# A change to a kernel

A Trainium2 kernel in Tile. Each change is traced through the code before it is run; then its result is given, and at the end why.

## The inputs

From the reference program:

~~~python
D_MODEL = 1024
BATCH = 1
SEQ = 1024
DEPTH = 2
CHUNK = 64
N_EVEN = (DEPTH + 1) // 2
N_ODD = DEPTH // 2
NORM_EPS = 1e-6
RW_WIDTH = D_MODEL // 2
RW_HEAD = 64
RW_HEADS = RW_WIDTH // RW_HEAD
RW_DECAY_LORA = 64
RW_AAA_LORA = 64
RW_GATE_LORA = 128
RW_COLS = 3 * RW_WIDTH + RW_DECAY_LORA + RW_AAA_LORA + RW_GATE_LORA
RW_LN_EPS = 64e-5
MB_WIDTH = D_MODEL // 2
MB_HEAD = 64
MB_HEADS = MB_WIDTH // MB_HEAD
MB_GROUPS = 2
MB_STATE = 128
MB_CONV = 4
MB_CONV_CH = MB_WIDTH + 2 * MB_GROUPS * MB_STATE
MB_COLS = MB_WIDTH + MB_CONV_CH + MB_HEADS
MB_NORM_EPS = 1e-5
EVEN_COLS = RW_COLS + MB_COLS
EVEN_OUT = RW_WIDTH + MB_WIDTH
ML_HEADS = 8
ML_V_WIDTH = D_MODEL
ML_QK_WIDTH = D_MODEL // 2
ML_DV = ML_V_WIDTH // ML_HEADS
ML_DQK = ML_QK_WIDTH // ML_HEADS
ML_GATE_CAP = 15.0
ODD_COLS = 2 * ML_QK_WIDTH + 2 * ML_V_WIDTH + 2 * ML_HEADS
N_MEM = 256
XA_HEADS = 4
XA_HEAD = D_MODEL // XA_HEADS
D_FF = 4 * D_MODEL
kernel_name = 'hybrid_rwkv7_mamba2_mlstm_trunk'
~~~

The reference program's inputs, by name, type and shape:

~~~text
x: float32 [1, 1024, 1024]
mem: float32 [1, 256, 1024]
norm_mix_pre: float32 [2, 1024]
norm_mix_post: float32 [2, 1024]
norm_xa_pre: float32 [2, 1024]
norm_xa_post: float32 [2, 1024]
norm_mem: float32 [2, 1024]
norm_ff_pre: float32 [2, 1024]
norm_ff_post: float32 [2, 1024]
xa_wq: float32 [2, 1024, 1024]
xa_wk: float32 [2, 1024, 1024]
xa_wv: float32 [2, 1024, 1024]
xa_wo: float32 [2, 1024, 1024]
ff_up: float32 [2, 1024, 4096]
ff_down: float32 [2, 4096, 1024]
ev_w_in: float32 [1, 1024, 3336]
ev_w_out: float32 [1, 1024, 1024]
rw_mu: float32 [1, 1792]
rw_w0: float32 [1, 512]
rw_w2: float32 [1, 64, 512]
rw_a0: float32 [1, 512]
rw_a2: float32 [1, 64, 512]
rw_g2: float32 [1, 128, 512]
rw_k_k: float32 [1, 512]
rw_k_a: float32 [1, 512]
rw_r_k: float32 [1, 8, 64]
rw_ln_w: float32 [1, 512]
rw_ln_b: float32 [1, 512]
mb_conv_w: float32 [1, 4, 1024]
mb_conv_b: float32 [1, 1024]
mb_dt_bias: float32 [1, 8]
mb_A_log: float32 [1, 8]
mb_D: float32 [1, 8]
mb_norm_w: float32 [1, 512]
ml_w_in: float32 [1, 1024, 3088]
ml_w_out: float32 [1, 1024, 1024]
ml_b_gates: float32 [1, 16]
ml_norm_w: float32 [1, 1024]
~~~

## The kernel

This version passes the check below. Parts that the changes do not touch are left out, as marked.

~~~python
import math
from contextlib import ExitStack
import numpy as np
import concourse.bass as bass
import concourse.tile as tile
from concourse import mybir
from concourse._compat import with_exitstack
F32 = mybir.dt.float32
F32R = mybir.dt.float32r
AF = mybir.ActivationFunctionType
ALU = mybir.AluOpType
P = 128
T = 1024
D = 1024
NT = T // P
NK = D // P
CH = 64
NCH = T // CH
# ... lines 19 to 27 left out
def const_table():
# ... lines 29 to 41 left out
    c[:, C_I64:C_I64 + CH] = s[:, None] == t[None, :]
# ... lines 43 to 61 stand in the diff
        self.pc = self.cp.tile([P, Q_N], F32, name="pc")
        nc.sync.dma_start(self.pc[:], A["pcols"])
        self.nh = self.cp.tile([P, 8], F32, name="nh")
        nc.gpsimd.memset(self.nh[:], -0.5)
        self.ident = self.ct[:, C_ID:C_ID + P]
        self.bones = self.ct[:, C_ONE:C_ONE + P]
    def n(self, s):
# ... lines 69 to 138 stand in the diff
        self.tick()
    def split(self, hi, lo, src):
        self.nc.scalar.activation(hi, src, AF.Copy)
        self.nc.vector.tensor_tensor(lo, src, hi.bitcast(F32), ALU.subtract)
# ... lines 143 to 163 left out
        def get(i):
            while len(got) <= min(i + ahead, len(specs) - 1):
                s = specs[len(got)]
                got.append(self.weights(**s) if isinstance(s, dict) else self.weights(s))
            w, got[i] = got[i], None
            return w
        return get
    def fm_half(self, ps, w, xt, h):
        sl = slice(512 * h, 512 * h + 512)
# ... lines 173 to 197 left out
        self.nc.scalar.activation(junk, src, AF.Square, accum_out=ss[:])
        return self.rstd(ss[:], n, NORM_EPS)
    def gain(self, row):
        g = self.ed.tile([P, D], F32, name=self.n("gain"), tag="gain", bufs=2)
# ... lines 202 to 210 left out
    def prenorm(self, x, gain, xn=None):
        if xn is None:
            xn = self.ed.tile([P, D], F32, name=self.n("xn"), tag="xn")[:]
        r = self.rms(x[:], xn)
        self.nc.vector.scalar_tensor_tensor(xn, x[:], r[:], gain[:], ALU.mult, ALU.mult)
        return xn
    def postnorm(self, ps, xsrc, xdst, gain, y=None):
        nc = self.nc
        xo = self.ed.tile([P, D], F32, name=self.n("xo"), tag="xo")
# ... lines 220 to 225 left out
        nc.sync.dma_start(xdst, xo[:])
        return xo
    def load_norm(self, src, gain, tiles, cond, free, done):
        yield cond
# ... lines 230 to 243 stand in the diff
        nc, A = self.nc, self.A
        p1, p2 = pools
        g = self.gain(A["norm_mem"][l])
        mh, ml = [p1.tile([P, NK, 256], F32R, name=self.n(s), tag=s) for s in ("mh", "ml")]
        done = [0]
        for mt in range(2):
            sl = slice(128 * mt, 128 * mt + 128)
            self.bg(self.load_norm(A["mem"][0, sl, :], g, lambda sl=sl: (mh[:, :, sl], ml[:, :, sl]), lambda: 0.0, lambda: True, done))
# ... lines 252 to 260 stand in the diff
        for i in range(2):
            ps = [self.psd() for _ in range(2)]
# ... lines 263 to 269 left out
            th, tl = [p1.tile([P, NK, 256], F32R, name=self.n(s), tag=f"{s}{i}") for s in ("th", "tl")]
            for mt in range(2):
                kv = p2.tile([P, D], F32, name=self.n("kv"), tag="kv")
                sc = 1.0 if i else 1.0 / 16
                if mt:
                    nc.scalar.activation(kv[:], ps[mt][:], AF.Copy, scale=sc)
# ... lines 276 to 282 stand in the diff
            self.until(lambda: cnt[1] >= 2 * i + 2)
            for h in range(4):
                w = [ws(16 + 8 * i + 2 * h), ws(17 + 8 * i + 2 * h)]
                for mt in range(2):
# ... lines 287 to 293 left out
                    if i:
                        o = p2.tile([P, 2, 1024], F32R, name=self.n("mo"), tag="mo")
                        self.split(o[:, 0, :], o[:, 1, :], ps[:])
                        nc.sync.dma_start(VP[2 * h + mt], o[:].bitcast(F32))
                    else:
# ... lines 299 to 311 stand in the diff
        nc.vector.scalar_tensor_tensor(out[:, 1:], ps[:, :T - 1], self.pc[:, Q_MU + col:Q_MU + col + 1], out[:, 1:], ALU.mult, ALU.add)
    def newton(self, x, y, u, eng=None):
# ... lines 314 to 318 left out
    def rw_pair(self, p, km, rm, vm, lora, wa, rm64, pool, pt, S):
        nc, pc = self.nc, self.pc
        mul, add = ALU.mult, ALU.add
# ... lines 322 to 329 stand in the diff
                ps = self.psm()
                self.mm(ps[:], wa[rows, 128 * p:128 * p + 128], lora[rows, sl])
                nc.scalar.activation(dst[:, sl], ps[:], AF.Sigmoid, bias=col(q))
        nc.scalar.activation(sq[:], km[:], AF.Square, scale=col(Q_KK))
        L = nt("xo")
        v3 = lambda x: x.rearrange("p (c t) -> p c t", t=CH)
# ... lines 336 to 342 stand in the diff
            nc.vector.tensor_scalar(sq[:, sl], ps[:], 1e-24, None, ALU.max)
        y = nt("xn")
        u = pt.tile([P, T], F32, name=self.n("u"), tag="tmp")
        nc.scalar.activation(y[:], sq[:], AF.Ln)
        nc.scalar.activation(y[:], y[:], AF.Exp, scale=-0.5)
        ar = pool.tile([P, 2, T], F32, name=self.n("ar"), tag="ar")
        eP = ar[:, 1, :]
        nc.scalar.activation(eP, L[:], AF.Exp, scale=-CDEC)
# ... lines 351 to 363 stand in the diff
        nc.gpsimd.tensor_tensor(eP, rm[:], eP, mul)
# ... lines 365 to 371 stand in the diff
        self.km_free[0] += 1
        D4 = S["FM"]
        for i, x in enumerate((bt, kt, ar[:, 0, :], vm)):
# ... lines 375 to 377 left out
        st = [pool.tile([P, NCH, 2, CH], F32, name=self.n(s), tag=s) for s in ("bk", "av")]
        for i, s in enumerate(st):
            for j in range(2):
# ... lines 381 to 387 stand in the diff
            self.mm(ps[:], rkw[:], k2[:, sl])
            nc.vector.tensor_tensor(bv[:, sl], ps[:], vm[:, sl], mul)
        self.vm_free[0] += 1
        nc.sync.dma_start(S["BV"][:, :, p, :].rearrange("w p t -> p w t"), bv[:].rearrange("p (w t) -> p w t", t=P))
# ... lines 392 to 398 stand in the diff
                    s = slice(CH * j, CH * j + CH)
                    cc = 4 * g + c
                    self.mm(pss[j][:, P * c:P * c + P], st[0][s, cc].rearrange("p a t -> p (a t)"), ar[s, :, CH * cc:CH * cc + CH])
            AB = pt.tile([P, 2, 4, P], F32, name=self.n("AB"), tag="tmp")
# ... lines 403 to 411 left out
                nc.sync.dma_start(S["TM"][i, cg, :, p, :].rearrange("c p t -> p c t"), tm[:])
        self.rw_done[0] += 1
    def rw_inverse(self, q, pool, pt, S):
        nc = self.nc
        yield lambda: 0.0 if self.rw_done[0] >= 2 * q + 2 else None
        B = 32
        As = pool.tile([P, B, B], F32, name=self.n("As"), tag="As")
        for a in range(2):
            for j in range(2):
                src = S["ABK"][:, CH * j:CH * j + CH, 2 * q + a, j, :]
                r0 = 64 * a + 32 * j
                for b in range(2):
# ... lines 424 to 430 stand in the diff
            if i < 8 and i % 4 == 1 or i >= 8:
                pr = pt.tile([P, B, B], F32, name=self.n("pr"), tag="tmp")
            pv = pr[:, :i, :i]
# ... lines 434 to 440 stand in the diff
                for j in range(2):
                    r0 = 64 * a + 32 * j
                    for b in range(2):
# ... lines 444 to 450 stand in the diff
        w, x = divmod(c, 2)
        cs = slice(CH * x, CH * x + CH)
        NB = 2
# ... lines 454 to 460 stand in the diff
            self.yw = pool.tile([P, 4, P], F32, name=self.n("yw"), tag="yw")
        ar, yw = self.ar, self.yw
        AB = pool.tile([P, 4, 2, P], F32, name=self.n("cAB"), tag="cAB")
        nc.sync.dma_start(AB[:], S["ABK"][c])
        BK = pool.tile([P, 4, 2, CH], F32, name=self.n("cBK"), tag="cBK")
        nc.sync.dma_start(BK[:].rearrange("p a j t -> p a (j t)"), S["TM"][0, c])
        UV = pool.tile([P, 4, 2, CH], F32, name=self.n("cUV"), tag="cUV")
        nc.sync.dma_start(UV[:].rearrange("p a j t -> p a (j t)"), S["TM"][1, c])
# ... lines 469 to 475 stand in the diff
        pv2 = q4(ps2[:, :256])
        for a, j, s, o in heads:
            self.mm(pv[s, a], AB[s, a, j, 0:CH], Tn[s, a])
        for a, j, s, o in heads:
            self.mm(pv2[s, a], AB[o, a, j, 0:CH], UV[o, a, j])
        X = nt("cX", 1)
# ... lines 482 to 494 stand in the diff
            ps = self.psm()
            pv = q4(ps[:, :256])
            for a, j, s, o in heads:
# ... lines 498 to 504 stand in the diff
            self.mm(pv[s, a], TT[s, a], R[s, a])
        nc.scalar.copy(UV[0:CH, :, 0, :], pv[0:CH])
        nc.vector.tensor_copy(UV[CH:, :, 1, :], pv[CH:])
        if S0 is not None:
            ps2 = self.psm()
            pv2 = q4(ps2[:, :256])
# ... lines 511 to 517 stand in the diff
            for a, j, s, o in heads:
                self.mm(pv[s, a], BK[:, a, j], UV[:, a, j])
            S1 = pool.tile([P, 4, CH], F32, name=self.n("S"), tag="S")
            pcb = self.PC[:, :, c].unsqueeze(2).broadcast_to([P, 4, CH])
            if S0 is None:
                nc.vector.tensor_tensor(S1[:], pv, pcb, mul)
            else:
# ... lines 525 to 531 stand in the diff
            self.mm(pv[s, a], UV[:, a, j], AB[:, a, j, CH:])
        if S0 is not None:
            nc.vector.tensor_tensor(yw[:, :, cs], yw[:, :, cs], pv, add)
        else:
# ... lines 536 to 547 stand in the diff
        nc.sync.dma_start(bv, S["BV"][w].rearrange("p a t -> p (a t)"))
        ps = self.psm()
# ... lines 550 to 556 stand in the diff
        nc.scalar.activation(y, sq, AF.Ln)
        nc.scalar.activation(y, y, AF.Exp, scale=-0.5)
        nc.vector.tensor_tensor(yc, yc, y, mul)
        nc.vector.tensor_tensor(y, y, y, mul)
        nc.vector.tensor_tensor(y, y, sq, mul)
        nc.vector.tensor_scalar(y, y, -0.5, 1.5, mul, add)
        nc.vector.tensor_tensor(yc, yc, y, mul)
        for a in range(4):
# ... lines 565 to 571 stand in the diff
        nc.vector.tensor_tensor(yc, yc, ps[:], mul)
        nc.sync.dma_start(S["YR"][w], yc)
        self.rp_done[0] += 1
    def yts(self, w):
        if w not in self.yt:
            self.yt[w] = [self.yp.tile([P, NK, P], F32R, name=self.n(s), tag=s) for s in ("yth", "ytl")]
            self.yt_n[w] = 0
# ... lines 579 to 585 stand in the diff
        col = lambda k: pc[:, Q_CW + 4 * i + k:Q_CW + 4 * i + k + 1]
# ... lines 587 to 618 left out
        ts = slice(P * t, P * t + P)
# ... lines 620 to 628 left out
    def mb_window(self, w, S, Db, pool):
        nc, ct = self.nc, self.ct
        mul, add, sub = ALU.mult, ALU.add, ALU.subtract
# ... lines 632 to 636 left out
        xbc = pool.tile([P, 8, P], F32, name=self.n("xbc"), tag="xbc", bufs=1)
# ... lines 638 to 640 left out
        aB = self.wr.tile([P, 8, P], F32, name=self.n("aB"), tag="wr")
        ad = S["AD"][0, :, ws]
# ... lines 643 to 649 stand in the diff
        aT = self.sm.tile([P, 2, 8], F32, name=self.n("aT"), tag="aT")
# ... lines 651 to 662 left out
        Bt = pool.tile([P, 2, P], F32, name=self.n("Bt"), tag="Bt", bufs=1)
# ... lines 664 to 667 left out
        G = self.wr.tile([P, 8, P], F32, name=self.n("G"), tag="wr")
# ... lines 669 to 675 left out
        nc.scalar.activation(ea[:, 0, :], aT[:, 0, :], AF.Exp)
        nc.vector.tensor_tensor(ea[:, 1, :], aB[:, :, P - 1], aT[:, 0, :], sub)
        nc.scalar.activation(ea[:, 1, :], ea[:, 1, :], AF.Exp)
# ... lines 679 to 685 stand in the diff
            for g in range(2):
                c = slice(256 * g, 256 * g + 256)
                self.mm(ps[:, c], Bt[:, g, :], xde[:, c])
# ... lines 689 to 712 left out
        for g in range(2):
            c = slice(256 * g, 256 * g + 256)
            nc.scalar.activation(jk[:, c], y[:, c], AF.Square, accum_out=ss[:, g:g + 1])
        r = self.rstd(ss[:], 256, MB_EPS, 2)
# ... lines 717 to 726 stand in the diff
        yt = self.yts(w)
        self.split(yt[0][:, 4:8, :], yt[1][:, 4:8, :], ps[:].rearrange("p (k t) -> p k t", t=P))
        self.split(yt[0][:, 0:4, :], yt[1][:, 0:4, :], yr[:].rearrange("p (k t) -> p k t", t=P))
# ... lines 730 to 732 left out
        ts = slice(P * w, P * w + P)
        yt = self.yt.pop(w)
# ... lines 735 to 741 left out
    def mixer0(self, xt, near, sides, prev, x_in, x_out, cond):
        nc, A, pc = self.nc, self.A, self.pc
        S = {"FM": self.scratch([4, P, 4, T]), "AR": self.scratch([NT, P, 4, 2, P]), "BV": self.scratch([NT, P, 4, P]),
             "ABK": self.scratch([NCH, P, 4, 2, P]), "TM": self.scratch([2, NCH, P, 4, P]), "T": self.scratch([2, NCH, P, 4, CH]),
# ... lines 746 to 754 stand in the diff
        pt = self.pool(near, "tmp", 2, sides[0])
# ... lines 756 to 761 left out
        sgd = pq.tile([P, T], F32, name="sgd")
# ... lines 763 to 782 left out
        lora = p1.tile([P, T], F32, name="lora")
# ... lines 784 to 795 left out
            g2 = p.tile([P, 512], F32, name="g2", bufs=1)
# ... lines 797 to 838 left out
    def mix_end(self, l, near, far, sides, pw, src, scales, x_in, x_out):
        wo = self.w8(pw)
        n = [0]
        def load():
# ... lines 843 to 856 stand in the diff
    def ml_gates(self, ps, pool, S):
        nc, pc = self.nc, self.pc
        mul, add, sub = ALU.mult, ALU.add, ALU.subtract
        nt = lambda s, n=8: pool.tile([n, T], F32, name=self.n(s), tag=s, bufs=1)
        gs = nt("gs", 40)
        bg = self.sm.tile([40, 1], F32, name=self.n("bg"), tag="bg")
# ... lines 863 to 875 left out
        rm = nt("rm")
# ... lines 877 to 900 left out
    def ml_window(self, w, S, pool):
        nc, ct = self.nc, self.ct
        mul, add = ALU.mult, ALU.add
        ws = slice(P * w, P * w + P)
        yield lambda: 0.0 if self.mw_done[0] >= w - 1 else None
        qk = pool.tile([P, 2, 4, P], F32, name=self.n("qk"), tag="qk")
        nc.sync.dma_start(qk[:], S["QK"][w])
        v1 = pool.tile([P, 8, P + 1], F32, name=self.n("v1"), tag="v1")
        nc.gpsimd.memset(v1[:, :, P:P + 1], 1.0)
        nc.sync.dma_start(v1[:, :, 0:P], S["V"][w].rearrange("p (h v) -> p h v", h=8))
        G = pool.tile([P, 8, P], F32, name=self.n("G"), tag="G")
        ap = S["G"][0, :, ws]
        nc.sync.dma_start(G[:], bass.AP(ap.tensor, ap.offset, [[0, P], [T, 8], [1, P]]))
        sib = pool.tile([P, 4, P], F32, name=self.n("sib"), tag="sib")
        for j in range(2):
            ap = S["G"][1, j:8, ws]
# ... lines 917 to 924 stand in the diff
# ... lines 925 to 931 left out
        qs = pool.tile([P, 4, P], F32, name=self.n("qs"), tag="qs", bufs=1)
# ... lines 933 to 936 left out
        for a in range(4):
            self.tr(ps[:, P * a:P * a + P], qk[:, 1, a, :])
# ... lines 939 to 945 stand in the diff
            self.mm(pss[h % 2][:, P * i:P * i + P], qk[hs(h), 1, i, :], qk[hs(h), 0, i, :])
        for g, ps in enumerate(pss):
            gv = G[:, g:8:2, :]
# ... lines 949 to 951 left out
        if w < NT - 1:
            C1 = pool.tile([P, 4, P + 1], F32, name=self.n("C"), tag="C")
            for g0, gn in ((0, 2), (2, 2)):
# ... lines 955 to 962 left out
                else:
                    for i in range(gn):
# ... lines 965 to 972 stand in the diff
# ... lines 973 to 989 left out
        for h in range(8):
            nc.scalar.activation(G[:, h, :], y[:, h, :], AF.Square, accum_out=ss[:, h:h + 1])
# ... lines 992 to 999 stand in the diff
        self.mw_done[0] += 1
    def mixer1(self, xt, near, sides, prev, x_in, x_out, cond):
        nc, A, pc = self.nc, self.A, self.pc
# ... lines 1003 to 1009 stand in the diff
        def gates(raw):
            rv = raw[:].rearrange("p (k c) -> p k c", c=P)
            nc.sync.dma_start(rv[:, :, 0:8], A["ml_g"][:, :, 0:8])
# ... lines 1013 to 1055 left out
        done, hl = [0], []
# ... lines 1057 to 1068 left out
    def xattn(self, l, near, sides, pw, xa, x_in, x_out, KP, VP):
        nc, A = self.nc, self.A
        pq, done, hl, used = xa
# ... lines 1072 to 1078 left out
        def pt(t):
# ... lines 1080 to 1091 stand in the diff
            pss = [self.psd() for t in ts]
            for k in range(NK):
                for t, ps in zip(ts, pss):
                    for hh in range(2):
                        sl = slice(512 * hh, 512 * hh + 512)
# ... lines 1097 to 1099 left out
        for t in range(NT):
# ... lines 1101 to 1112 left out
            pr.append(self.wr.tile([P, 1024], F32, name=self.n("p"), tag="wr") if t < 2 else p1.tile([P, 1024], F32, name=self.n("p"), tag=f"p{t}"))
            for h4 in range(4):
                c = slice(256 * h4, 256 * h4 + 256)
                nc.scalar.activation(pr[t][:, c], ps[:, c], AF.Exp, bias=mx[:, h4:h4 + 1], accum_out=sm[:, h4:h4 + 1])
            rs = self.sm.tile([P, 4], F32, name=self.n("rs"), tag="rs")
# ... lines 1118 to 1124 stand in the diff
        g_post = self.gain(A["norm_xa_post"][l])
        g_ff = self.gain(A["norm_ff_pre"][l])
        fin = [0]
# ... lines 1128 to 1134 stand in the diff
                sl = slice(512 * hh, 512 * hh + 512)
                for k in range(NK):
                    self.mm3(ps[:, sl], (h[:, k, :], lo[:, k, :]), (vp[k][0][:, sl], vp[k][1][:, sl]), k == 0, k == NK - 1)
            if t + 2 < NT:
# ... lines 1139 to 1145 stand in the diff
    def mlp(self, l, xt, qx, side, x_in, x_out, cond, l_next=None):
        nc, A = self.nc, self.A
        NC = 16
        KC = 4096 // NC // P
        ca, ctx = ExitStack(), ExitStack()
# ... lines 1151 to 1160 left out
        fin = [0]
# ... lines 1162 to 1179 left out
        def add(ps, t, h, c):
            sl = slice(512 * h, 512 * h + 512)
            if c == 0:
                nc.vector.tensor_copy(acc[:, t, sl], ps[:])
            else:
                nc.vector.tensor_tensor(acc[:, t, sl], ps[:], acc[:, t, sl], ALU.add)
        def finish(t):
            ts = slice(P * t, P * t + P)
            yield lambda: 0.0 if l_next is None or fin[0] >= t - 1 else None
# ... lines 1189 to 1195 stand in the diff
            wd = wds(c)
            nxt = up(c + 1)
            for t in range(NT):
# ... lines 1199 to 1206 left out
        xt_next = g_next = None
# ... lines 1208 to 1210 left out
        th = [(t, h) for t in range(NT) for h in range(2)]
# ... lines 1212 to 1228 left out
        return xt_next, lambda n=NT: fin[0] >= n, ca
    def run(self, out):
        A, nc = self.A, self.nc
        KP = [self.scratch([NK, P, 2, 1024]) for _ in range(2)]
        VP = [self.scratch([NK, P, 2, 1024]) for _ in range(2)]
        xs = [A["x"][0]] + [self.scratch([T, D]) for _ in range(5)] + [out[0]]
        near = ExitStack()
        xt = self.xtp(self.pool(near, "xt", 1, "left"))
        with ExitStack() as ctx:
            self.wb = self.pool(ctx, "wb", 4, "right")
            pools = self.pool(ctx, "mp", 1, "right"), self.pool(ctx, "mq", 2, "right")
            g = self.gain(A["norm_mix_pre"][0])
            done = [0]
            for l in range(2):
                self.memside(l, KP[l], VP[l], pools)
                if l == 0:
                    for t in range(NT):
                        ts = slice(P * t, P * t + P)
                        self.bg(self.load_norm(A["x"][0, ts, :], g, lambda ts=ts: (xt[0][:, :, ts], xt[1][:, :, ts]),
                                               lambda t=t: 0.0 if done[0] > t - 2 else None, lambda: True, done))
            self.drain()
        cond = lambda n=NT: done[0] >= n
        prev = ExitStack()
        for l in range(2):
            sides = ("left", "right")[::1 - 2 * l]
            near, pw, xa = (self.mixer0, self.mixer1)[l](xt, near, sides, prev, xs[3 * l], xs[3 * l + 1], cond)
            xt, qx, far, cond = self.xattn(l, near, sides, pw, xa, xs[3 * l + 1], xs[3 * l + 2], KP[l], VP[l])
            xt, cond, prev = self.mlp(l, xt, qx, sides[0], xs[3 * l + 2], xs[3 * l + 3], cond, 1 if l == 0 else None)
            near = far
        prev.close()
        near.close()
# ... lines 1260 to 1305 left out
~~~

## The check

Each version is built for the chip and then run in the instruction-level simulator with its race detector on. The run must end, and the outputs must be finite and agree with the reference within bounds. A version can fail by a data race, a semaphore race, a deadlock, NaN or inf, wrong values, a read of memory that it has not written, or a refusal by the build. The simulator fills memory that was never written with NaN and refuses most reads of bytes that still belong to an earlier tile. Tile gives a tile its slot at its first write; tiles of one tag take their slots in the order in which the code first writes them, while other ready work may be reordered; a deadlock over slots is found when the kernel is built.

## Change 1, to the kernel above

~~~diff
--- before.py
+++ after.py
@@ -43,19 +43,140 @@
     return c
 def row_bcast(ap, n, parts=P):
     return bass.AP(ap.tensor, ap.offset, [[0, parts], [1, n]])
+class Plan:
+    def __init__(self):
+        self.t = dict.fromkeys(("pe", "act", "dve", "pool", "sync", "swq"), 0.0)
+        self.writes, self.reads, self.base = {}, {}, {}
+        self.psum, self.dram = set(), set()
+        self.table = None
+    def span(self, ap):
+        dims = list(ap.ap)
+        lo = ap.offset
+        if ap.tensor.name not in self.dram:
+            lo %= max(dims[0][0], 1)
+            dims = dims[1:]
+        dims = [(st, c) for st, c in dims if c > 1 and st > 0]
+        hi = lo + sum(st * (c - 1) for st, c in dims) + 1
+        dims.sort(reverse=True)
+        run = 1
+        while dims and dims[-1][0] <= run:
+            st, c = dims.pop()
+            run = max(run, st * (c - 1) + run)
+        starts = [lo]
+        for st, c in dims:
+            if len(starts) * c > 64:
+                return lo, hi, None
+            starts = [x + st * i for x in starts for i in range(c)]
+        return lo, hi, (starts, run)
+    @staticmethod
+    def meet(a, b):
+        if a[0] >= b[1] or b[0] >= a[1]:
+            return False
+        if a[2] is None or b[2] is None:
+            return True
+        return any(x < y + b[2][1] and y < x + a[2][1] for x in a[2][0] for y in b[2][0])
+    def ready(self, ap):
+        w = self.writes.get(ap.tensor.name)
+        if not w:
+            return 0.0
+        m = self.span(ap)
+        return max([t for s, t in w if self.meet(s, m)], default=0.0)
+    def wrote(self, ap, t):
+        m = self.span(ap)
+        w = self.writes.setdefault(ap.tensor.name, [])
+        w[:] = [e for e in w if not (m[0] <= e[0][0] and e[0][1] <= m[1] and e[1] <= t and (m[2] is None or len(m[2][0]) == 1))][-40:]
+        w.append((m, t))
+    def last(self, name):
+        return max([self.reads.get(name, 0.0), self.base.get(name, 0.0)] + [t for _, t in self.writes.get(name, ())])
+    def run(self, key, price, ins, outs, lat=0.1):
+        t = self.t[key]
+        for x in ins:
+            t = max(t, self.ready(x) + 0.05)
+        for x in outs:
+            n = x.tensor.name
+            t = max(t, self.base.get(n, 0.0))
+            if key != "pe":
+                t = max(t, self.reads.get(n, 0.0) if n not in self.dram else 0.0)
+        t += price
+        self.t[key] = t
+        for x in ins:
+            n = x.tensor.name
+            self.reads[n] = max(self.reads.get(n, 0.0), t)
+        for x in outs:
+            self.wrote(x, t + lat)
+    def call(self, key, op, a, k):
+        aps = [x for x in a if isinstance(x, bass.AP)]
+        outs = [k["out"]] if "out" in k else [aps.pop(0)]
+        if k.get("accum_out") is not None:
+            outs.append(k["accum_out"])
+        ins = aps + [x for q, x in k.items() if isinstance(x, bass.AP) and q not in ("out", "accum_out")]
+        size = lambda x: math.prod(c for _, c in x.ap[1:])
+        n = max(size(x) for x in ins[:2] + outs[:1])
+        if op == "dma_start":
+            x = outs[0] if outs[0].tensor.name in self.dram else ins[0]
+            full = math.prod(c for _, c in x.ap)
+            occ = full * 4 / 3.4e5 * (1.0 if x.ap[-1][0] == 1 and x.ap[-1][1] >= 128 else 2.0)
+            return self.run("swq" if key == "pool" else "sync", occ, ins, outs, 2.0)
+        if key == "dve":
+            wide = sum(size(x) > 1 for x in ins) > 1 or op in ("tensor_reduce", "tensor_tensor_scan") or any(x.tensor.name in self.psum for x in ins)
+            price = 0.065 + n / (960 if wide else 1900)
+        elif key == "act":
+            price = 0.05 + n * 0.0009
+            f = a[2] if len(a) > 2 else None
+            g = "e" if f in (AF.Exp, AF.Ln) else "s" if f == AF.Sigmoid else "t" if f == AF.Tanh else None
+            if g is not None and g != self.table:
+                self.table, price = g, price + 1.3
+        else:
+            price = 0.05 + n * (0.0022 if op == "tensor_tensor" else 0.0009)
+        self.run(key, price, ins, outs)
+class Engine:
+    def __init__(self, plan, key, eng):
+        self.plan, self.key, self.eng = plan, key, eng
+    def __getattr__(self, op):
+        f = getattr(self.eng, op)
+        def call(*a, **k):
+            r = f(*a, **k)
+            self.plan.call(self.key, op, a, k)
+            return r
+        return call
+class Core:
+    def __init__(self, plan, nc):
+        self.tensor = nc.tensor
+        self.vector, self.scalar, self.gpsimd, self.sync = (
+            Engine(plan, q, e) for q, e in (("dve", nc.vector), ("act", nc.scalar), ("pool", nc.gpsimd), ("sync", nc.sync)))
+class Pool:
+    def __init__(self, plan, pool, bufs):
+        self.plan, self.pool, self.bufs, self.live = plan, pool, bufs, {}
+    def tile(self, shape, dt, name, tag=None, bufs=None):
+        k = {} if tag is None else {"tag": tag}
+        if bufs is not None:
+            k["bufs"] = bufs
+        t = self.pool.tile(shape, dt, name=name, **k)
+        n = t[:].tensor.name
+        v = self.live.setdefault(tag or name, [])
+        if len(v) >= (bufs or self.bufs):
+            v.sort(key=self.plan.last)
+            self.plan.base[n] = self.plan.last(v.pop(0))
+        v.append(n)
+        return t
+    def free(self, tag, bufs=None):
+        v = self.live.get(tag, ())
+        return 0.0 if len(v) < (bufs or self.bufs) else min(map(self.plan.last, v))
 class Trunk:
     def __init__(self, ctx, tc, A):
-        self.ctx, self.tc, self.nc, self.A = ctx, tc, tc.nc, A
+        self.plan = Plan()
+        self.clock = self.plan.t
+        self.ctx, self.tc, self.nc, self.A = ctx, tc, Core(self.plan, tc.nc), A
         nc = self.nc
         self.uid = 0
-        self.pt = 0.0
         self.streams = []
+        self.plan.dram.update(x.tensor.name for x in A.values())
         self.cp = self.pool(ctx, "const")
         self.sm = self.pool(ctx, "small", 4)
         self.ed = self.pool(ctx, "edge", 2)
         self.wr = self.pool(ctx, "wr", 2)
-        self.pd = ctx.enter_context(tc.tile_pool(name="pd", bufs=2, space=bass.MemoryType.PSUM))
-        self.pm = ctx.enter_context(tc.tile_pool(name="pm", bufs=4, space=bass.MemoryType.PSUM))
+        self.pd = Pool(self.plan, ctx.enter_context(tc.tile_pool(name="pd", bufs=2, space=bass.MemoryType.PSUM)), 2)
+        self.pm = Pool(self.plan, ctx.enter_context(tc.tile_pool(name="pm", bufs=4, space=bass.MemoryType.PSUM)), 4)
         self.dram = ctx.enter_context(tc.tile_pool(name="scratch", bufs=1, space=bass.MemoryType.DRAM))
         self.ct = self.cp.tile([P, C_N], F32, name="ct")
         nc.sync.dma_start(self.ct[:], A["consts"])
@@ -69,70 +190,79 @@
         self.uid += 1
         return f"{s}_{self.uid}"
     def pool(self, ctx, name, bufs=1, side=None):
-        return ctx.enter_context(self.tc.tile_pool(name=self.n(name), bufs=bufs, reuse_waits="tile", side=side))
+        return Pool(self.plan, ctx.enter_context(self.tc.tile_pool(name=self.n(name), bufs=bufs, reuse_waits="tile", side=side)), bufs)
     def scratch(self, shape, dt=F32):
         nm = self.n("scr")
-        return self.dram.tile(shape, dt, name=nm, tag=nm)
+        t = self.dram.tile(shape, dt, name=nm, tag=nm)
+        self.plan.dram.add(t[:].tensor.name)
+        return t
     def xtp(self, pool):
         return [pool.tile([P, NK, T], F32R, name=self.n(s), tag=s) for s in ("xth", "xtl")]
     def w8(self, pool):
         t = [pool.tile([P, 2, 1024], F32R, name=self.n("w8"), tag=f"w{k}") for k in range(NK)]
         return [(x[:, 0, :], x[:, 1, :]) for x in t]
     def psd(self):
-        return self.pd.tile([P, 1024], F32, name=self.n("pd"), tag="pd")
+        t = self.pd.tile([P, 1024], F32, name=self.n("pd"), tag="pd")
+        self.plan.psum.add(t[:].tensor.name)
+        return t
     def psm(self):
-        return self.pm.tile([P, 512], F32, name=self.n("pm"), tag="pm")
-    def bg(self, gen, lat=0.0, first=False):
-        s = [self.pt + lat, gen, self.pt]
+        t = self.pm.tile([P, 512], F32, name=self.n("pm"), tag="pm")
+        self.plan.psum.add(t[:].tensor.name)
+        return t
+    def bg(self, gen, first=False):
+        s = [lambda: 0.0, gen, self.clock["pe"]]
         if first:
             self.streams.insert(0, s)
         else:
             self.streams.append(s)
+    def ready(self, *tiles):
+        return max(self.plan.ready(x if isinstance(x, bass.AP) else x[:]) for x in tiles)
+    def idle(self, eng, lead):
+        return lambda: self.clock[eng] - lead
     def _ready(self, s):
-        r = s[0]() if callable(s[0]) else s[0]
-        return None if r is None else max(r, s[2])
+        r = s[0]()
+        return None if r is None else max(r, s[2], self.pm.free("pm"))
     def _step(self, s):
         try:
             y = next(s[1])
-            s[0] = y if callable(y) else self.pt + y
-            s[2] = self.pt
+            s[0] = y if callable(y) else lambda y=y: self.ready(*y)
+            s[2] = self.clock["pe"]
         except StopIteration:
             self.streams.remove(s)
+    def _best(self):
+        best = None
+        for s in self.streams:
+            r = self._ready(s)
+            if r is not None and (best is None or r < best[0]):
+                best = (r, s)
+        return best
     def tick(self):
-        again = True
-        while again:
-            again = False
-            for s in self.streams:
-                r = self._ready(s)
-                if r is not None and r <= self.pt:
-                    self._step(s)
-                    again = True
-                    break
+        self.fill(0.0)
+    def fill(self, t):
+        while True:
+            b = self._best()
+            if b is None or b[0] > max(t, self.clock["pe"]):
+                break
+            self._step(b[1])
     def until(self, cond):
         while not cond():
-            best = None
-            for s in self.streams:
-                r = self._ready(s)
-                if r is not None and (best is None or r < best[0]):
-                    best = (r, s)
-            assert best is not None, "streams wait for each other"
-            self.pt = max(self.pt, best[0])
-            self._step(best[1])
+            b = self._best()
+            assert b is not None, "streams wait for each other"
+            self._step(b[1])
     def drain(self):
         self.until(lambda: not self.streams)
     def mm(self, out, lhsT, rhs, start=True, stop=True):
-        n = 1
-        for _, c in rhs.ap[1:]:
-            n *= c
-        if lhsT.dtype == F32R:
-            self.pt += max(0.1225, n / 2400 + 0.003)
-        else:
-            self.pt += max(0.1, 4 * n / 2400 + 0.02)
+        n = math.prod(c for _, c in rhs.ap[1:])
+        price = max(0.1225, n / 2400 + 0.003) if lhsT.dtype == F32R else max(0.08, 4 * n / 2400 + 0.01)
+        self.plan.run("pe", price, (lhsT, rhs), (out,), 0.2)
         self.nc.tensor.matmul(out, lhsT=lhsT, rhs=rhs, start=start, stop=stop)
     def tr(self, out, in_, ident=None):
-        self.pt += 0.1225
+        self.plan.run("pe", 0.1225, (in_,), (out,), 0.2)
         self.nc.tensor.transpose(out, in_, self.ident if ident is None else ident)
     def mm3(self, out, a, b, start, stop):
+        need = max(self.ready(*a, *b), self.plan.base.get(out.tensor.name, 0.0))
+        if need > self.clock["pe"]:
+            self.fill(need)
         self.mm(out, a[0], b[0], start, False)
         self.mm(out, a[0], b[1], False, False)
         self.mm(out, a[1], b[0], False, stop)
@@ -230,14 +360,13 @@
         x = self.ed.tile([P, D], F32, name=self.n("x"), tag="xo")
         self.nc.sync.dma_start(x[:], src)
         xn = self.prenorm(x, gain)
-        yield 6.5
-        yield lambda: 0.0 if free() else None
+        yield lambda: self.ready(xn) if free() else None
         hi, lo = tiles()
         self.transpose_split(xn, hi, lo)
         done[0] += 1
-    def tail_norm(self, xo, gain, hi, lo, done, lat=5.0, xn=None):
-        xn = self.prenorm(xo, gain, xn)
-        yield lat
+    def tail_norm(self, xo, gain, hi, lo, done):
+        xn = self.prenorm(xo, gain)
+        yield (xn,)
         self.transpose_split(xn, hi, lo)
         done[0] += 1
     def memside(self, l, KP, VP, pools):
@@ -252,9 +381,8 @@
         ws = self.wstream([A[w][l, 128 * k:128 * k + 128, :] for w in ("xa_wk", "xa_wv", "xa_wqT", "xa_wo") for k in range(NK)], 2)
         ths = []
         def turn(kv, hi, lo, cnt):
+            yield (kv,)
             self.transpose_split(kv, hi, lo)
-            cnt[0] += 1
-            yield 2.0
             cnt[1] += 1
         cnt = [0, 0]
         self.until(lambda: done[0] == 2)
@@ -276,7 +404,7 @@
                 else:
                     nc.vector.tensor_scalar(kv[:], ps[mt][:], sc, None, ALU.mult)
                 sl = slice(128 * mt, 128 * mt + 128)
-                self.bg(turn(kv, th[:, :, sl], tl[:, :, sl], cnt), 3.0 + mt)
+                self.bg(turn(kv, th[:, :, sl], tl[:, :, sl], cnt))
             ths.append((th, tl))
         for i in range(2):
             th, tl = ths[i]
@@ -299,13 +427,13 @@
                         kv = p2.tile([P, D], F32, name=self.n("kv"), tag="kv")
                         nc.scalar.copy(kv[:], ps[:])
                         def store(kv, c0):
+                            yield (kv,)
                             o = p2.tile([P, 2, 1024], F32R, name=self.n("mo"), tag="mo")
                             ov = o[:].rearrange("p a (k m) -> p a k m", m=128)
                             self.transpose_split(kv, ov[:, 0], ov[:, 1])
                             for a in range(2):
                                 nc.sync.dma_start(KP[:, :, a, c0:c0 + 128].rearrange("k p m -> p k m"), ov[:, a].bitcast(F32))
-                            yield 0.0
-                        self.bg(store(kv, 256 * h + 128 * mt), 2.0)
+                        self.bg(store(kv, 256 * h + 128 * mt))
     def mix_tile(self, ps, col, out):
         nc = self.nc
         nc.scalar.activation(out, ps[:], AF.Copy, scale=self.omu[:, col:col + 1])
@@ -322,8 +450,7 @@
         col = lambda q: pc[:, q + p:q + p + 1]
         nt = lambda s: self.ed.tile([P, T], F32, name=self.n(s), tag=s)
         H = (slice(0, 512), slice(512, 1024))
-        yield lambda: 0.0 if self.rw_done[0] >= p else None
-        yield 1.5
+        yield lambda: self.ready(lora, km, rm, vm) if self.rw_done[0] >= p else None
         sg, a, sq = nt("xo"), nt("gain"), nt("xn")
         for rows, dst, q in ((slice(0, 64), sg, Q_W0), (slice(64, 128), a, Q_A0)):
             for sl in H:
@@ -336,7 +463,7 @@
         nc.vector.tensor_tensor_scan(L[:], rm64[:], sg[:], 0.0, mul, add)
         rkw = self.sm.tile([P, P], F32, name=self.n("rkw"), tag="rkw", bufs=1)
         nc.gpsimd.tensor_scalar(rkw[:], self.bones, col(Q_RK), None, mul)
-        yield 2.0
+        yield (sq, rkw)
         for sl in H:
             ps = self.psm()
             self.mm(ps[:], self.bones, sq[:, sl])
@@ -351,13 +478,13 @@
         eN = nt("gain")
         nc.scalar.activation(eN[:], L[:], AF.Exp, scale=CDEC)
         self.newton(sq[:], y[:], u[:])
-        yield 4.0
+        yield self.idle("dve", 1.0)
         kn = nt("xo")
         nc.vector.scalar_tensor_tensor(kn[:], km[:], col(Q_KK), y[:], mul, mul)
         bt = nt("xn")
         nc.vector.tensor_tensor(bt[:], kn[:], a[:], mul)
         nc.vector.tensor_tensor(bt[:], bt[:], eN[:], mul)
-        yield 3.5
+        yield self.idle("dve", 1.0)
         nc.vector.scalar_tensor_tensor(v3(ar[:, 0, :])[:, :, 1:], v3(kn[:])[:, :, 1:], -1.0, v3(eP)[:, :, 0:CH - 1], mul, mul)
         nc.gpsimd.tensor_scalar(v3(ar[:, 0, :])[:, :, 0], v3(kn[:])[:, :, 0], -1.0, None, mul)
         nc.gpsimd.tensor_copy(self.PC[:, p, :], v3(eP)[:, :, CH - 1])
@@ -365,7 +492,7 @@
         k2 = nt("xn")
         nc.scalar.activation(k2[:], a[:], AF.Identity, scale=col(Q_KA), bias=self.oka[:, p:p + 1])
         nc.vector.tensor_tensor(k2[:], k2[:], km[:], mul)
-        yield 3.5
+        yield self.idle("dve", 1.0)
         kt = nt("xo")
         nc.vector.tensor_tensor(kt[:], k2[:], eN[:], mul)
         nc.gpsimd.tensor_tensor(k2[:], k2[:], rm[:], mul)
@@ -381,7 +508,7 @@
                 rows = slice(CH * j, CH * j + CH)
                 for x in range(2):
                     nc.sync.dma_start(s[rows, :, x ^ j, :], D4[p, rows, 2 * i + x, :].rearrange("p (c t) -> p c t", t=CH))
-        yield 10.0
+        yield (*st, k2)
         bv = nt("xn")
         for sl in H:
             ps = self.psm()
@@ -392,7 +519,7 @@
         muv = self.ct[:, C_MU:C_MU + P].unsqueeze(1).broadcast_to([P, 4, P])
         for g in range(4):
             cg = slice(4 * g, 4 * g + 4)
-            yield 0.5
+            yield lambda: max(pt.free("tmp"), pool.free("tm0"), pool.free("tm1"))
             pss = [self.psm() for _ in range(2)]
             for c in range(4):
                 for j in range(2):
@@ -424,7 +551,7 @@
                     v = src[:, B * b:B * b + B, B * b:B * b + B]
                     nc.sync.dma_start(As[r0 + 16 * b:r0 + 16 * b + 16], v)
         Ts = pool.tile([P, B, B], F32, name=self.n("Ts"), tag="Ts")
-        yield 6.0
+        yield (As,)
         nc.gpsimd.memset(Ts[:], 0.0)
         nc.gpsimd.memset(Ts[:].rearrange("p i k -> p (i k)")[:, 0:B * B:B + 1], 1.0)
         for i in range(1, B):
@@ -434,7 +561,7 @@
             nc.vector.tensor_tensor(pv, Ts[:, :i, :i].rearrange("p k j -> p j k"), As[:, :i, i].unsqueeze(1).broadcast_to([P, i, i]), ALU.mult)
             nc.vector.tensor_reduce(Ts[:, i, :i], pv, mybir.AxisListType.X, ALU.add)
             if i >= 7 or i % 4 == 0:
-                yield 0.5 + 0.004 * i * i
+                yield self.idle("dve", 0.4)
         nc.vector.tensor_copy(As[:], Ts[:].rearrange("p i k -> p k i"))
         for n_, x in enumerate((Ts, As)):
             for a in range(2):
@@ -444,7 +571,6 @@
                         dst = S["T"][n_, :, CH * j + B * b:CH * j + B * b + B, 2 * q + a, B * b:B * b + B]
                         nc.sync.dma_start(dst, x[r0 + 16 * b:r0 + 16 * b + 16])
         self.inv_done[0] += 1
-        self.inv_t = self.pt + 5.0
     def rw_chunk(self, c, S, pool, sgd, g2):
         nc, ct = self.nc, self.ct
         mul, add = ALU.mult, ALU.add
@@ -454,7 +580,7 @@
         q4 = lambda v: v.rearrange("p (a t) -> p a t", a=4)
         nt = lambda s, b=None: pool.tile([P, 4, CH], F32, name=self.n(s), tag=s, bufs=b)
         heads = [(a, j, slice(CH * j, CH * j + CH), slice(CH - CH * j, 2 * CH - CH * j)) for a in range(4) for j in range(2)]
-        yield lambda: self.inv_t if self.inv_done[0] == 2 and self.ck_done[0] >= c + 1 - NB and self.rp_done[0] >= w - 1 else None
+        yield lambda: 0.0 if self.inv_done[0] == 2 and self.ck_done[0] >= c + 1 - NB and self.rp_done[0] >= w - 1 else None
         if x == 0:
             self.ar = pool.tile([P, 4, 2, P], F32, name=self.n("car"), tag="car")
             nc.sync.dma_start(self.ar[:], S["AR"][w])
@@ -469,7 +595,7 @@
         Tn, TT = nt("cT"), nt("cTT")
         nc.sync.dma_start(Tn[:], S["T"][0, c])
         nc.sync.dma_start(TT[:], S["T"][1, c])
-        yield 4.5
+        yield (AB, BK, UV, Tn, TT)
         ps = self.psm()
         pv = q4(ps[:, :256])
         ps2 = self.psm()
@@ -482,13 +608,13 @@
         nc.vector.tensor_tensor(X[:], pv, ct[:, C_LEV + 4 * CH:C_LEV + 5 * CH].unsqueeze(1).broadcast_to([P, 4, CH]), mul)
         akv = nt("akv")
         nc.scalar.copy(akv[:], pv2)
-        yield 1.0
+        yield (X,)
         ps = self.psm()
         pv = q4(ps[:, :256])
         for a, j, s, o in heads:
             self.mm(pv[s, a], X[s, a], TT[s, a])
         nc.vector.tensor_tensor(TT[:], pv, TT[:], add)
-        yield lambda: self.S_t if self.S_c == c else None
+        yield lambda: None if self.S_c != c else self.ready(TT) if self.S0 is None else self.ready(TT, self.S0)
         S0 = self.S0
         R = akv
         if S0 is not None:
@@ -498,7 +624,7 @@
                 self.mm(pv[s, a], ar[s, a, 0, cs], S0[s, a])
             R = nt("cR")
             nc.vector.tensor_tensor(R[:], pv, akv[:], add)
-            yield 0.8
+            yield (R,)
         ps = self.psm()
         pv = q4(ps[:, :256])
         for a, j, s, o in heads:
@@ -511,7 +637,7 @@
             for a, j, s, o in heads:
                 self.mm(pv2[s, a], S0[s, a], ar[s, a, 1, cs])
             nc.scalar.copy(yw[:, :, cs], pv2)
-        yield 0.8
+        yield (UV,)
         if c < NCH - 1:
             ps = self.psm()
             pv = q4(ps[:, :256])
@@ -525,7 +651,7 @@
                 tmp = nt("Stmp", 1)
                 nc.vector.tensor_tensor(tmp[:], pv, S0[:], add)
                 nc.vector.tensor_tensor(S1[:], tmp[:], pcb, mul)
-            self.S0, self.S_c, self.S_t = S1, c + 1, self.pt + 1.2
+            self.S0, self.S_c = S1, c + 1
         ps = self.psm()
         pv = q4(ps[:, :256])
         for a, j, s, o in heads:
@@ -536,12 +662,12 @@
             nc.scalar.copy(yw[:, :, cs], pv)
         self.ck_done[0] += 1
         if x == 1:
-            self.bg(self.rw_post(w, yw, S, pool, sgd, g2), 1.0)
+            self.bg(self.rw_post(w, yw, S, pool, sgd, g2))
     def rw_post(self, w, yw, S, pool, sgd, g2):
         nc, pc = self.nc, self.pc
         mul, add = ALU.mult, ALU.add
         f = lambda x: x.rearrange("p a t -> p (a t)")
-        yield lambda: 0.0 if self.rp_done[0] >= w else None
+        yield lambda: self.ready(yw) if self.rp_done[0] >= w else None
         t1 = self.ed.tile([P, 2, 512], F32, name=self.n("pt"), tag="xo")
         t2 = self.ed.tile([P, 2, 512], F32, name=self.n("pt"), tag="xn")
         yc, bv, sq, y = t1[:, 0, :], t1[:, 1, :], t2[:, 0, :], t2[:, 1, :]
@@ -550,7 +676,7 @@
         self.mm(ps[:], self.bones, f(yw[:]))
         nc.vector.scalar_tensor_tensor(yc, ps[:], -1.0 / CH, f(yw[:]), mul, add)
         nc.scalar.activation(sq, yc, AF.Square)
-        yield 2.0
+        yield (sq,)
         ps = self.psm()
         self.mm(ps[:], self.bones, sq)
         nc.vector.tensor_scalar(sq, ps[:], 1.0 / CH, RW_LN_EPS, mul, add)
@@ -565,7 +691,7 @@
             c = slice(128 * a, 128 * a + 128)
             nc.vector.tensor_scalar(yc[:, c], yc[:, c], pc[:, Q_LW + a:Q_LW + a + 1], pc[:, Q_LB + a:Q_LB + a + 1], mul, add)
         nc.gpsimd.tensor_tensor(yc, yc, bv, add)
-        yield 6.0
+        yield (yc,)
         ps = self.psm()
         for a in range(4):
             self.mm(ps[:, 128 * a:128 * a + 128], g2[:, 128 * a:128 * a + 128], sgd[:, 128 * w:128 * w + 128])
@@ -579,7 +705,6 @@
         return self.yt[w]
     def yt_part(self, w):
         self.yt_n[w] += 1
-        self.yt_t[w] = self.pt + 1.5
     def mb_conv(self, i, ps, pool, S):
         nc, pc = self.nc, self.pc
         e = pool.tile([P, T], F32, name=self.n("ce"), tag="cv")
@@ -643,7 +768,7 @@
         nc.sync.dma_start(aB[:], bass.AP(ad.tensor, ad.offset, [[0, P], [T, 8], [1, P]]))
         a8 = pool.tile([8, 2, P], F32, name=self.n("a8"), tag="a8", bufs=1)
         nc.sync.dma_start(a8[:], S["AD"][:, :, ws].rearrange("a h t -> h a t"))
-        yield 4.5
+        yield (xbc, aB, a8)
         ps = self.psm()
         for i in range(2):
             self.tr(ps[:, 8 * i:8 * i + 8], a8[:, i, :], self.ident[0:8, 0:8])
@@ -679,7 +804,7 @@
         nc.scalar.activation(ea[:, 2, :], aB[:, :, P - 1], AF.Exp)
         xde = nt("xde")
         nc.gpsimd.tensor_tensor(h8(xde[:]), h8(xdt[:]), b64(ea[:, 1, :]), mul)
-        yield 6.0
+        yield (G, xde, Bt)
         M0 = self.M0
         if w < NT - 1:
             ps = self.psm()
@@ -717,10 +842,10 @@
         for g in range(2):
             c = slice(256 * g, 256 * g + 256)
             nc.vector.tensor_scalar(y[:, c], y[:, c], r[:, g:g + 1], None, mul)
-        yield 7.0
         yield lambda: 0.0 if self.op_done[0] >= w - 1 and self.rp_done[0] > w else None
         yr = pool.tile([P, 512], F32, name=self.n("yr"), tag="yr", bufs=1)
         nc.sync.dma_start(yr[:], S["YR"][w])
+        yield (y, yr)
         ps = self.psm()
         for i in range(4):
             self.tr(ps[:, 128 * i:128 * i + 128], y[:, 128 * i:128 * i + 128])
@@ -746,9 +871,9 @@
              "YR": self.scratch([NT, P, 512]), "XBC": self.scratch([NT, P, 8, P]), "Z": self.scratch([NT, P, 512]), "AD": self.scratch([2, 8, T])}
         self.S0 = self.M0 = None
         self.km_free, self.vm_free, self.mw_s = [0], [0], [0]
-        self.S_c, self.S_t, self.inv_t = 0, 0.0, 0.0
+        self.S_c = 0
         self.rw_done, self.inv_done, self.ck_done, self.mw_done = [0], [0], [0], [0]
-        self.yt, self.yt_n, self.yt_t = {}, {}, {}
+        self.yt, self.yt_n = {}, {}
         self.rp_done, self.op_done = [0], [0]
         far = ExitStack()
         self.wb = self.pool(near, "wb", 3, sides[0])
@@ -843,14 +968,13 @@
             for k in range(NK):
                 self.weights(src[0, P * k:P * k + P, :], scale=scales[k], into=wo[k])
                 n[0] += 1
-                yield 1.2
+                yield self.idle("dve", 1.5)
         self.bg(load(), first=True)
         g = self.gain(self.A["norm_mix_post"][l])
         xa = self.xa_begin(l, near, sides, x_out)
         self.until(lambda: n[0] == NK)
         for w in range(NT):
             self.until(lambda: self.yt_n.get(w) == 1)
-            self.pt = max(self.pt, self.yt_t[w])
             self.outproj(w, wo, x_in, x_out, g)
         far.close()
         return near, pw, xa
@@ -917,8 +1041,7 @@
             nc.sync.dma_start(sib[CH * j:CH * j + CH], bass.AP(ap.tensor, ap.offset, [[0, CH], [2 * T, 4], [1, P]]))
         g3 = pool.tile([8, 3, P], F32, name=self.n("g3"), tag="g3")
         nc.sync.dma_start(g3[:], S["G"][2:5, :, ws].rearrange("a h t -> h a t"))
-        yield 5.0
-        yield lambda: 0.0 if self.mw_y[0] >= w else None
+        yield lambda: self.ready(qk, v1, G, sib, g3) if self.mw_y[0] >= w else None
         ps = self.psm()
         for i in range(3):
             self.tr(ps[:, 8 * i:8 * i + 8], g3[:, i, :], self.ident[0:8, 0:8])
@@ -939,7 +1062,7 @@
         kw = pool.tile([P, 8, CH], F32, name=self.n("kw"), tag="kw", bufs=1)
         if w < NT - 1:
             nc.vector.tensor_tensor(kw[:], ps[:].rearrange("p (h c) -> p h c", h=8), gT[:, 1, :].unsqueeze(2).broadcast_to([P, 8, CH]), mul)
-        yield 5.5
+        yield (G, kw if w < NT - 1 else G, qs if w > 0 else G)
         pss = [self.psm() for _ in range(2)]
         for h in range(8):
             i = h // 2
@@ -965,8 +1088,7 @@
                         a = g0 + i
                         nc.vector.scalar_tensor_tensor(C1[:, a, :], C0[:, a, :], sib[:, a, P - 1:P], pv[:, i, :], mul, add)
             self.C0, self.C_w = C1, w + 1
-        yield 0.5
-        yield lambda: 0.0 if self.mw_done[0] >= w and self.o_done[0] > w else None
+        yield lambda: self.ready(G) if self.mw_done[0] >= w and self.o_done[0] > w else None
         y = self.ed.tile([P, 8, P], F32, name=self.n("ly"), tag="xn")
         so = self.ed.tile([P, 8, P], F32, name=self.n("so"), tag="xo")
         nc.sync.dma_start(so[:].rearrange("p h v -> p (h v)"), S["O"][w])
@@ -992,8 +1114,7 @@
         r = self.rstd(ss[:], P, NORM_EPS, 8)
         for h in range(8):
             nc.vector.scalar_tensor_tensor(y[:, h, :], y[:, h, :], r[:, h:h + 1], so[:, h, :], mul, mul)
-        yield 12.0
-        yield lambda: 0.0 if self.op_done[0] >= w - 1 else None
+        yield lambda: self.ready(y) if self.op_done[0] >= w - 1 else None
         yt = self.yts(w)
         self.transpose_split(y[:].rearrange("p h v -> p (h v)"), yt[0], yt[1])
         self.yt_part(w)
@@ -1003,7 +1124,7 @@
         S = {"QK": self.scratch([NT, P, 2, 4, P]), "V": self.scratch([NT, P, D]), "O": self.scratch([NT, P, D]), "G": self.scratch([5, 8, T])}
         self.C0, self.C_w = None, 0
         self.mw_done, self.mw_y, self.o_done = [0], [0], [0]
-        self.yt, self.yt_n, self.yt_t = {}, {}, {}
+        self.yt, self.yt_n = {}, {}
         self.rp_done, self.op_done = [0], [0]
         far = ExitStack()
         self.wb = self.pool(near, "wb", 6, sides[0])
@@ -1080,12 +1201,11 @@
             h = [pq.tile([P, NK, 128], F32R, name=self.n(s), tag=s) for s in ("sh", "sl")]
             hl.append(h)
             def gen():
-                yield lambda: p_t[t] if t in p_t else None
+                yield lambda: self.ready(pr[t]) if len(pr) > t and t in p_t else None
                 self.transpose_split(pr[t], h[0], h[1])
                 pdone[0] += 1
-                p_r[t] = self.pt + 1.5
             self.bg(gen())
-        p_t, p_r, pdone, pr = {}, {}, [0], []
+        p_t, pdone, pr = set(), [0], []
         vp = None
         def scores(ts):
             self.until(lambda: done[0] > ts[-1])
@@ -1118,7 +1238,7 @@
             nc.vector.reciprocal(rs[:], sm[:])
             pv = pr[t][:].rearrange("p (h m) -> p h m", m=256)
             nc.gpsimd.tensor_tensor(pv, pv, rs[:].unsqueeze(2).broadcast_to([P, 4, 256]), ALU.mult)
-            p_t[t] = self.pt + 6.0
+            p_t.add(t)
         kc.close()
         qx = self.pool(far, "xt", 1, sides[1])
         xt = self.xtp(qx)
@@ -1128,7 +1248,6 @@
         for t in range(NT):
             ts = slice(128 * t, 128 * t + 128)
             self.until(lambda: pdone[0] > t)
-            self.pt = max(self.pt, p_r[t])
             h, lo = hl[NT + t]
             ps = self.psd()
             for hh in range(2):
@@ -1139,7 +1258,7 @@
                 pt(t + 2)
             self.until(lambda: fin[0] >= t - 1)
             xo = self.postnorm(ps[:], x_in[ts, :], x_out[ts, :], g_post)
-            self.bg(self.tail_norm(xo, g_ff, xt[0][:, :, ts], xt[1][:, :, ts], fin, 9.0))
+            self.bg(self.tail_norm(xo, g_ff, xt[0][:, :, ts], xt[1][:, :, ts], fin))
         self.until(lambda: fin[0] >= 4)
         near.close()
         return xt, qx, far, lambda n=NT: fin[0] >= n
@@ -1189,7 +1308,7 @@
             y = self.wr.tile([P, T], F32, name=self.n("yn"), tag="wr")
             xo = self.postnorm(acc[:, t, :], x_in[ts, :], x_out[ts, :], g_post, y[:])
             if l_next is not None:
-                yield from self.tail_norm(xo, g_next, xt_next[0][:, :, ts], xt_next[1][:, :, ts], fin, 9.0)
+                yield from self.tail_norm(xo, g_next, xt_next[0][:, :, ts], xt_next[1][:, :, ts], fin)
         wds = lambda c: [ws(2 * KC * c + KC + j) for j in range(KC)]
         us = up(0)
         for c in range(NC - 2):
~~~

### Trace

1. The diff, hunk by hunk.
- New `Plan`, `Engine`, `Core`, `Pool`: a host-side clock, with wrappers round `nc.vector/scalar/gpsimd/sync` and the pools. `pd` (2 bufs) and `pm` (4 bufs) keep their shapes.
- `bg`, `_ready`, `_step`, `tick`, `fill`, `until`: streams are picked by planned time; `mm3` gains `self.fill(need)` before its three matmuls.
- `load_norm`, `tail_norm`: numeric yields become readiness yields (tags `xo`, `xn`).
- `turn`: yield moves first, `cnt[0]` dropped. `store`: yield moves first (tags `kv`, `mo`).
- `mb_window`: `yield 7.0` removed, `yield (y, yr)` added after the `yr` load.
- `mix_end`, `ml_window`, `xattn`, `mlp`: yield values; `yt_t`, `p_r` dropped; `p_t` becomes a set.
No engine instruction or operand changes; only the order of tracing changes.

2. Do the wrappers break a call? `Pool.tile(shape, dt, name, tag, bufs)` needs `name`; each printed call passes it. An untagged call such as `pq.tile([P, T], F32, name="sgd")` passes no tag on, as before. In `Plan.call`, `memset(self.nh[:], -0.5)` gives `ins = []` and `n` from `outs[:1]`, so `max` has an argument. `activation(hi, src, AF.Copy)` gives `a[2] = AF.Copy`; `scalar.copy` has two arguments and `f = None`. `dma_start(xdst, xo[:])` pops the destination as output. The printed DRAM operands are slices, `bass.AP(...)` or whole inputs such as `A["consts"]`. Calls in the omitted lines cannot be checked.

3. Do the new yields get valid operands? `ready` takes an AP or indexes `x[:]`. `yield (G, kw if w < NT - 1 else G, qs if w > 0 else G)` at w=7 names G for `kw`, at w=0 G for `qs`. An unwritten tile gives `ready` 0.0. In `rw_chunk` at c=0, `self.S0 is None` selects `self.ready(TT)`. `pool.free("tm0")` on an unknown tag returns 0.0 as `len(()) < bufs`. All valid.

4. Data gates. Every counter condition survives: `S_c != c`, `inv_done == 2`, `ck_done`, `rp_done`, `mw_done`, `o_done`, `op_done`. Reads of DRAM scratch are therefore still traced after their writes, and Tile orders them. `p_t.add(t)` follows the last write of `pr[t]`. The new value-only yields never return None, so the assertion "streams wait for each other" gains no new trigger.

5. What bounded the number of open streams on a tag? Partly counters, partly the removed delays. A tile of a 2-slot tag needs one of the tiles that hold the two slots released, that is, all its uses finished. Tiles of one tag are first written in code order. A cycle forms when each tile that holds a slot of the tag has a reader that is traced after the first write of the waiting tile and depends on it, directly or through another tag.

6. `load_norm` for x, tags `xo`, `xn`, bufs 2. Stream t opens when `done[0] > t - 2`. t=0 and t=1 open at done=0, t=2 at done=1, t=7 at done=6. At most two x streams are open. The two `mem` streams of l=1 have the condition `lambda: 0.0` and are started while x streams may be open, so up to four `xn` tiles can be written before their transposes. That alone is no cycle: the third `xn` write waits for the transposes of one of the first two, which need a PSUM tile from `transpose_split`, whose body is left out.

7. `turn`, tag `kv`, bufs 2. For i=0, mt=0,1 write kv0, kv1 and queue two streams. Before, `turn` ran after 3.0+mt of PE time; now after `ready(kv)`. For i=1 the code takes `ps = [self.psd() for _ in range(2)]`, both `pd` slots, and runs `mm3`. kv2 needs kv0 or kv1 released, and kv2's write releases `ps[0]`. `turn` for kv0 is stepped inside `fill(need)` or `tick`. In `fill`, `need` includes `base` of the new `pd` tile, about the time kv0 was written, and `ready(kv0)` is that time plus 0.1, so `turn` is traced after the first matmuls of i=1. If the transposes take `psd()`, that tile is third on `pd` and waits on kv2, which waits on the transposes. The old delay of 3.0 gave the same position, so this path holds no new cycle.

8. `store`, tags `kv`, `mo`. kv(h,mt) is written, then the next group's matmuls run: 8 k × 2 halves × 3 matmuls at about 0.216 is near 10 time units. `ready(kv)` likely passes inside that group or the next, so `store` is likely traced before kv two later is written.

9. `rw_pair` against `rw_inverse`, tag `tmp`, bufs 2. `pr` is not held across `yield self.idle("dve", 0.4)` for i<8 (allocated at i=1, 5; yield at i=4 precedes the new tile; at i=7 the yield ends its use). For i≥8 each trip takes a fresh `pr` and finishes it before the yield. `u` is written in `newton` and no later printed line reads it. `AB` is used within one step. No holder crosses a yield.

10. `rw_pair` on the `ed` tags, with `load_norm` finished. Order on `xo`: sg, L, kn, kt; on `xn`: sq, y, bt, k2, bv. bv needs bt released; bt goes to `D4` before the yield. Pairs are serial through `rw_done[0] >= p`. The cycle does not form here.

11. The late phase of mixer0: `rw_post` holds `t1` (`xo`) across two yields and `t2` (`xn`) across the first; `outproj` calls `postnorm`, which takes `xo`, and the `xa_begin` streams (left out) take `xn` and likely `xo`. `rp_done[0] > w` in `mb_window` puts `rw_post(w)` before `outproj(w)`, but no counter ties the `rw_post` of a later window to `outproj(w)`; the delays 2.0, 6.0, 7.0 set the interleaving. With the change, `fill(need)` steps streams in the middle of `outproj`, while its `psd` tile is open. A sequence: t2 written; two more `xn` tiles written while `rw_post` sits at `yield (yc,)`. The second needs t2 or the first of them released. t2's last printed reader is `tensor_tensor(yc, yc, y, mul)`, before that yield; `t1` is still read after it, behind a `psm()` matmul. A third `xo` then waits until `t1` or the other holder of an `xo` slot is released; `t1` is released only behind that matmul, which needs a free `pm` slot. Each printed `psm` tile is read within its own step, yet such a reader may write a waiting tile: `scalar_tensor_tensor(yc, ps[:], ...)` follows the `bv` load into a new `t1`.

12. `ml_window`: `y` (`xn`) and `so` (`xo`) are held across `ready(y)`, serial by `mw_done[0] >= w`. The step that transposes `y` waits on `op_done[0] >= w - 1`. Meanwhile `postnorm` takes `xn`; if two further `xn` tiles are written first and `outproj(w-2)` or its `pd` slot depends on the second, the transposes of `y` take `yts` tiles and PSUM behind it, closing a cycle. The removed `yield 12.0` lengthened that hold, so the change shortens it.

13. `tail_norm` in `xattn`: `until(fin[0] >= t - 1)` keeps two streams open. `bg` now defers `prenorm` until `pm.free("pm")` passes, as the old first step also ran through `tick`. At t=2, `xo`2 needs `xo`0, read by `prenorm`0, done since fin≥1. Closed by that counter. In `mlp`, `finish` has the same gate.

14. PSUM groups: `fill` runs before the three matmuls, and stepped streams take other tiles, so no `start` lands in an open group's bank.

15. Weighing. Operands are unchanged, counters keep every read after its write, and Tile supplies the waits, so wrong values, races and unwritten reads are unlikely. The open risks are a slot cycle on `xo`/`xn`/`pd` from the new order (steps 6, 11), found at build, and a wrapper error in omitted calls. No printed sequence closes such a cycle. The riskiest point is `self.fill(need)` in `mm3` stepping `rw_post` during `outproj`; `rp_done[0] >= w` and the `fin`/`op_done` gates bound the holders. The forecast is a pass, with deadlock next.

Verdict before the run: it passes the check (chance of passing: 57 in 100).

### Result

The version deadlocked.

~~~text
DeadlockException: Deadlock detected!
Tile Ts_752_4454 (needed by I-4520, InstMemset from kernel.py::138) is waiting for a slot of tag 'Ts' of pool 'r2_405' (bufs=1); all of that tag's slots are held by Ts_577_3316.
Tile As_751_4445 (needed by I-4446, InstDMACopy from kernel.py::138) is waiting for a slot of tag 'As' of pool 'r2_405' (bufs=1); all of that tag's slots are held by As_576_3307.
Tile pt_1050_5836 (needed by I-5838, InstDMACopy from kernel.py::138) is waiting for a slot of tag 'xo' of pool 'edge_3' (bufs=2); all of that tag's slots are held by pt_920_5225, pt_955_5396.
Tile w8_1464_8031 (needed by I-8039, InstDMACopy from kernel.py::138) is waiting for a slot of tag 'w0' of pool 'w8_799' (bufs=1); all of that tag's slots are held by w8_800_4765.
Tile gain_1563_8597 (needed by I-8598, InstDMACopy from kernel.py::138) is waiting for a slot of tag 'gain' of pool 'edge_3' (bufs=2); all of that tag's slots are held by gain_808_4773, gain_810_4778.
Tile w8_1465_8032 (needed by I-8041, InstDMACopy from kernel.py::138) is waiting for a slot of tag 'w1' of pool 'w8_799' (bufs=1); all of that tag's slots are held by w8_801_4766.
If the tiles on a line above must be live at the same time, raise bufs= for their tag or give some of them another tag.
  line 1421, in kernel: with tile.TileContext(nc) as tc:
~~~

## Trying a fix

The message's first two lines set the second `rw_inverse` (`As_751`, `Ts_752`) against the first (`As_576`, `Ts_577`), each tag with one slot. The opening gate asks only `rw_done[0] >= 2 * q + 2`. The change replaced `yield 0.5 + 0.004 * i * i` by `yield self.idle("dve", 0.4)`, so a planned DVE backlog can hold q=0 back until q=1 opens. Both then trace `pr` tiles on `tmp`. A `pr` of q=1 needs `As_751` and `Ts_752`, which need all uses of q=0's tiles; q=0's later `pr` tiles come behind it in the tag's write order. That closes a cycle. The `xo`, `w0`, `w1` and `gain` lines are likely work stalled behind the missing inverse. The repair can order the inverses; a gate on `inv_done` needs no space.

~~~diff
--- before.py
+++ after.py
@@ -541,5 +541,5 @@
     def rw_inverse(self, q, pool, pt, S):
         nc = self.nc
-        yield lambda: 0.0 if self.rw_done[0] >= 2 * q + 2 else None
+        yield lambda: 0.0 if self.rw_done[0] >= 2 * q + 2 and self.inv_done[0] >= q else None
         B = 32
         As = pool.tile([P, B, B], F32, name=self.n("As"), tag="As")
~~~

With the gate, q=1 takes `As`, `Ts` and its `pr` tiles only after q=0 has traced its last stores, so no `pr` of q=1 stands before one of q=0. The first inverse always returns a planned time, so the gate cannot starve; `rw_chunk` already waits for `inv_done[0] == 2`. Slots and space are unchanged. The main risk is a hidden slot cycle on `xo` or `xn` in the later overlap of `rw_post`, `outproj` and the norm streams. Chance of passing: 70 in 100.

The patched version passed the check.

The run confirms that ordering the two inverses removes the deadlock, and it shows no later slot cycle in this check; the patched version was not run on a chip. The patch cures the fault. It gives up only the tracing of q=1 beside q=0, and one slot each for `As` and `Ts` never allowed both to be held at once. The try states the edge over `tmp` flatly; the message names no `tmp` tile, and the calls that pass `pt` are left out, so that edge is likely. The try also says that the first inverse always returns a planned time. Its opening gate returns None until `rw_done[0]` reaches 2, and only from then on does it return a time; the new gate still cannot starve, since the first inverse does not wait for the second.

## Why change 1 failed

The rule comes from the check's statement: a tile gets its slot at its first write, and tiles of one tag are first written in code order. A stream that is started again while its predecessor still holds a one-slot tile must therefore not put, on a tag that both share, first writes that depend on its own waiting tile ahead of those that the predecessor needs to finish. Before the change no counter kept the inverses apart; the fixed delays likely did.

On a chip. The build stops while the instructions are being ordered, so no program exists and nothing reaches a chip.

The trace in hindsight. Step 9 went wrong. It set `rw_inverse` against `rw_pair` on tag `tmp` only, and closed with "No holder crosses a yield." That holds for the printed `tmp` tiles it listed, but it left out `As` and `Ts`, which are written before the loop and read after it, across 26 yields (i=4 and i=7 to 31), plus `yield (As,)` for `As`. The step never set q=0 against q=1, though the printed gate holds no `inv_done` term, unlike `rw_done[0] >= p` in `rw_pair` or `rp_done[0] >= w` in `rw_post`. Step 5 stated its test for a 2-slot tag, and no step applied it to the single slots of `As` and `Ts`. Step 4 checked that the counters survive, not whether each stream has one against its own successor. Step 8 counts 8 k per group, but the printed `w` holds two weight tiles of 128 rows each, so a group is likely 2 × 2 × 3 = 12 matmuls, about 2.6 time units and not 10. Step 12 says that `so` is held across `ready(y)`, but its last printed reader, the `scalar_tensor_tensor` into `y`, comes before that yield; only `y` is read after it. Step 15 named `fill(need)` with `rw_post` as riskiest; the patched version keeps that code and passes. Its list of open slot risks, `xo`/`xn`/`pd`, left out `As` and `Ts`, and its forecast of a pass was wrong. The printed allocations do not show bufs=1.

To carry over. When a change replaces fixed delays between traced streams with readiness tests, list each generator that is started more than once and holds a tagged tile across a yield. Check that a counter in its gate keeps the open instances within that tag's bufs, or that no later instance puts a first write that depends on its waiting tile ahead of one on the same tag that an earlier instance still needs.
